# A change to a kernel

A Trainium2 kernel in raw Bass. Each change is traced through the code before it is run; then its result is given, and at the end why.

## The inputs

From the reference program:

~~~python
D_MODEL = 1024
BATCH = 1
SEQ = 1024
DEPTH = 2
DEC_BATCH = 8
DEC_SEQ = 8
PAST_LEN = 8192
PAGE_SIZE = 128
N_MIXERS = 2
N_RET_LAYERS = (DEPTH + 1) // 2
N_SSM_LAYERS = DEPTH // 2
RET_HEADS = 4
RET_DK = D_MODEL // RET_HEADS
RET_DV = 2 * RET_DK
RET_VW = RET_HEADS * RET_DV
RET_IN = 2 * RET_HEADS * RET_DK + 2 * RET_VW
SSM_DINNER = 2 * D_MODEL
SSM_HEADDIM = 64
SSM_HEADS = SSM_DINNER // SSM_HEADDIM
SSM_GROUPS = 8
SSM_DSTATE = 128
SSM_CONV = 4
SSM_CONVDIM = SSM_DINNER + 2 * SSM_GROUPS * SSM_DSTATE
SSM_IN = 2 * SSM_DINNER + 2 * SSM_GROUPS * SSM_DSTATE + SSM_HEADS
CHUNK = 128
ROPE_BASE = 10000.0
EPS = 1e-6
kernel_name = "retnet_mamba2_interleaved_decode_step"
_drawn_inputs = setup_inputs
def setup_inputs(seed: int = 0) -> dict:
    key = jax.random.key(seed)
    ks = jax.random.split(key, 24)
    nr, ns = N_RET_LAYERS, N_SSM_LAYERS
    f32 = jnp.float32
    dt0 = jnp.exp(jax.random.uniform(ks[17], (ns, SSM_HEADS), f32) * (math.log(0.1) - math.log(0.001)) + math.log(0.001))
    return {
        "x_prompt": jax.random.normal(ks[0], (BATCH, SEQ, D_MODEL), f32),
        "x_sample": jax.random.normal(ks[1], (DEC_BATCH, DEC_SEQ, D_MODEL), f32),
        "state_ret": 0.1 * jax.random.normal(ks[2], (nr, DEC_BATCH, RET_HEADS, RET_DK, RET_DV), f32),
        "state_ssm": 0.1 * jax.random.normal(ks[3], (ns, DEC_BATCH, SSM_HEADS, SSM_DSTATE, SSM_HEADDIM), f32),
        "state_conv": jax.random.normal(ks[4], (ns, DEC_BATCH, SSM_CONV - 1, SSM_CONVDIM), f32),
        "ret_norm": 1.0 + 0.02 * jax.random.normal(ks[5], (nr, D_MODEL), f32),
        "ret_w_in": jax.random.normal(ks[6], (nr, D_MODEL, RET_IN), f32) * D_MODEL ** -0.5,
        "ret_head_norm": 1.0 + 0.02 * jax.random.normal(ks[7], (nr, RET_VW), f32),
        "ret_w_out": jax.random.normal(ks[8], (nr, RET_VW, D_MODEL), f32) * RET_VW ** -0.5,
        "ssm_norm": 1.0 + 0.02 * jax.random.normal(ks[9], (ns, D_MODEL), f32),
        "ssm_w_in": jax.random.normal(ks[10], (ns, D_MODEL, SSM_IN), f32) * D_MODEL ** -0.5,
        "ssm_conv_w": jax.random.normal(ks[11], (ns, SSM_CONV, SSM_CONVDIM), f32) * SSM_CONV ** -0.5,
        "ssm_conv_b": 0.01 * jax.random.normal(ks[12], (ns, SSM_CONVDIM), f32),
        "ssm_dt_bias": dt0 + jnp.log(-jnp.expm1(-dt0)),
        "ssm_a_log": jnp.log(jax.random.uniform(ks[13], (ns, SSM_HEADS), f32, 1.0, 16.0)),
        "ssm_d": 1.0 + 0.02 * jax.random.normal(ks[14], (ns, SSM_HEADS), f32),
        "ssm_gate_norm": 1.0 + 0.02 * jax.random.normal(ks[15], (ns, SSM_DINNER), f32),
        "ssm_w_out": jax.random.normal(ks[16], (ns, SSM_DINNER, D_MODEL), f32) * SSM_DINNER ** -0.5,
        "final_norm": 1.0 + 0.02 * jax.random.normal(ks[18], (D_MODEL,), f32),
    }
def setup_inputs(seed=0):
    import zlib
    import numpy as np
    out = dict(_drawn_inputs(seed))
    spreads = {}
    factors = {'ret_head_norm': 3.385,
     'ssm_conv_b': 3.686,
     'ssm_d': 7.986,
     'ssm_gate_norm': 4.233,
     'final_norm': 2.895}
    for name, (base, spread) in spreads.items():
        noise = np.random.default_rng([zlib.crc32(name.encode()), seed]).standard_normal(out[name].shape)
        drawn = base * np.exp(spread * noise) if base else spread * noise
        out[name] = __import__('jax').numpy.asarray(drawn.astype(out[name].dtype))
    for name, factor in factors.items():
        out[name] = (out[name] * factor).astype(out[name].dtype)
    return out
~~~

## The kernel

This version passes the check below. Parts that the changes do not touch are left out, as marked.

~~~python
import numpy as np
import concourse.bass as bass
from concourse import mybir
from contextlib import ExitStack
F32 = mybir.dt.float32
F32R = mybir.dt.float32r
ALU = mybir.AluOpType
ACT = mybir.ActivationFunctionType
P = 128
D = 1024
SEQ = 1024
DB, DS = 8, 8
NS = DB * DS
T = SEQ + NS
KD = D // P
BLK = 4
TB = T // BLK
BANK = 512
NCH = SEQ // P
RH, RDK, RDV = 4, 256, 512
RIN = 2 * RH * RDK + 2 * RH * RDV
INNER = 2 * D
KI = INNER // P
SG, SHG, SDS, SHD = 8, 4, 128, 64
# ... lines 25 to 32 left out
CROWS = TAP + 1 + DB * (TAP - 1)
B = 8
def shape_constants():
# ... lines 36 to 46 left out
    rdec = np.zeros((RH, P, P + NS))
    rdec[:, :, :P] = decay
    rdec[:, :NS, P:] = decay_s / gam[:, None, None] ** (t % DS + 1)[None, None, :]
    rq = np.broadcast_to(gam[:, None, None] ** (i[None, None, :] + 1), (RH, P, P))
    rcol = np.zeros((RH, P, 5))
    rcol[:, :, 0] = gam[:, None] ** (P - 1 - i)[None, :] * scale
    rcol[:, :, 1] = gam[:, None] ** (DS - 1 - i % DS)[None, :] * scale
    rcol[:, :, 2] = (gam ** P)[:, None]
    rcol[:, :, 3] = (gam ** DS)[:, None]
    rcol[:, :, 4] = gam[:, None] ** (i % DS + 1)[None, :]
    far = -1e30
    f = np.float32
    return {
        "ident": np.eye(P, dtype=f),
        "ones": np.ones((P, P), f),
        "cos": np.cos(ang.astype(f)).astype(f),
        "sin": np.sin(ang.astype(f)).astype(f),
        "rdec": rdec.astype(f), "rq": np.ascontiguousarray(rq).astype(f),
        "rcol": rcol.astype(f),
        "seqcol_twice": (i[:, None] % NS // DS == np.arange(DB)[None, :]).astype(f),
        "seqcol": (t[:, None] // DS == np.arange(DB)[None, :]).astype(f),
        "least": np.where(i[:, None] <= i[None, :], -far, far).astype(f),
        "least_s": np.where(same & (t[:, None] <= t[None, :]), -far, far).astype(f),
        "upto": (i[:, None] <= i[None, :]).astype(f),
        "upto_s": (same & (t[:, None] <= t[None, :])).astype(f),
        "same_s": same.astype(f),
    }
def dma_wait(eng, sem, n):
    eng.wait_ge(sem, 16 * n)
# ... lines 76 to 82 stand in the diff
    NT, NH = len(TILES), len(TILES) // 2
    XB, TP = 3, 3
    ORDER = (0, 1, 2, 3, 4, 5, 6)
    ORDER_1 = (0, 2, 5, 3, 1, 4, 6)
    A11, S2, A12, S3, S1, A22, S4 = range(7)
    A21 = S4
    B11, T2, B21, T3, T1, T4, B22 = range(7)
    SPLIT = (B11, B21, B22, T3, T1, T2, T4)
    ADDED = {T1: 1, T3: 2, T2: 3, T4: 4}
    SLOT, SLOT_1 = (0, 1, 2, 3, 0, 1, 2), (0, 0, 2, 1, 2, 3, 1)
    kinds = ["copy"] * (INNER // P // 2) + ["rope"] * (RH * RDK // P) + ["gate"] * (INNER // P // 2)
    ROPE = kinds.index("rope")
    COLS = {"copy": 2 * RH * RDK // P, "rope": -2 * ROPE, "gate": 0}
    w_v = A["ret_w_in"][0, :, :].rearrange("(k p) n -> p k n", p=P)
    sample = A["x_sample"].rearrange("b s d -> (b s) d")
    with ExitStack() as ctx:
        xh = sb(ctx, "x1hi", [P, 7, KH, HT], F32R)
        with ExitStack() as c:
# ... lines 101 to 106 left out
        ident = sb(ctx, "x1ident", [P, P], F32)
# ... lines 108 to 127 left out
        x_in = [sem(f"x1_in{t}") for t in range(NT)]
        (ident_in, gain_in, eps_in, squared, log, root, normed, turned, x_raw, x_hi, x22, s1_raw, s3_raw, s2_raw, s4_raw, s_hi,
         xa, xs1, xs3, xs2, xs4, s4_hi) = (sem("x1_" + n) for n in (
             "ident_in", "gain_in", "eps_in", "squared", "log", "root", "normed", "turned", "raw", "hi", "22", "s1_raw", "s3_raw",
             "s2_raw", "s4_raw", "s_hi", "a", "s1", "s3", "s2", "s4", "s4_hi"))
        units, taken, raw_first = sem("y1_units"), sem("y1_taken"), sem("x1_raw_first")
        raw_in, raw_done, added, w_high, w_low, tables_in = (
            sem("w1_" + n) for n in ("raw_in", "raw_done", "added", "high", "low", "tables_in"))
        mm, s1_done, c11, u2_done, u3_done, u4_done, c22, c21, c12, crossed, roped, tanhed, gated = (
            sem("y1_" + n) for n in ("mm", "s1", "c11", "u2", "u3", "u4", "c22", "c21", "c12", "crossed", "roped", "tanhed", "gated"))
        stored = [sem("y1_stored0"), sem("y1_stored1")]
# ... lines 139 to 163 left out
        with nc.Block() as block:
            @block.sync
            def _(sp):
# ... lines 167 to 179 left out
                def store(u, v, s, kind):
                    for j in range(2):
# ... lines 182 to 186 left out
                        if kind == "gate":
                            sp.wait_ge(gated, 4 * u - 4 * kinds.index("gate") + 3 + j)
                        if kind == "rope":
                            chunks, rows = (x[bass.ds(u - ROPE, 1), ..., j, :] for x in qk_out)
                        else:
                            at = (0 if kind == "copy" else 4) + 2 * s + j
                            chunks, rows = (x[bass.ds(v - kinds.index(kind) // 2, 1), ..., at, :] for x in vg_out)
                        sp.dma_start(chunks.rearrange("o c p t -> p (o c) t"),
                                     C[s][:, j, 0:SEQ].rearrange("p (c t) -> p c t", t=P)).then_inc(stored[s], 16)
# ... lines 196 to 201 stand in the diff
                        sp.wait_ge(raw_done, u + 2)
                        load_raw(u + 2, kinds[u + 2] if isinstance(v, int) else kind)
                sp.dma_start(ident[:, :], A["ident"]).then_inc(ident_in, 16)
                load_x(0)
                sp.dma_start(gB[:, :], A["ret_norm"][0, :].unsqueeze(0).to_broadcast([P, D])).then_inc(gain_in, 16)
                load_x(1)
                load_x(2)
                load_raw(0, kinds[0])
                for t in range(XB, NT):
                    load_x(t)
                sp.wait_ge(raw_done, 1)
                load_raw(1, kinds[1])
                sp.wait_ge(s1_raw, 2)
                sp.dma_start(cos[:, :], A["cos"]).then_inc(tables_in, 16)
# ... lines 216 to 223 stand in the diff
                    for k in range(KH):
                        for j, (w, x) in enumerate(((wh, xh), (wh, xl), (wl, xh))):
                            last = nc.tensor.matmul(bank[:, 2 * at + i, 0:HB], w[s][:, idx, k, :],
                                                    x[:, idx, k, i * HB:(i + 1) * HB],
                                                    start=(k == 0 and j == 0), stop=(k == KH - 1 and j == 2))
                    if i == 1:
                        last.then_inc(mm, 1)
                def weights(u, idx):
                    pe.wait_ge(w_low, 7 * u + SPLIT.index(idx) + 1)
                def turn(t):
# ... lines 234 to 237 left out
                    for k in range(KD):
                        last = nc.tensor.transpose(turn_ps[t % TP][:, k * w:(k + 1) * w], xin[0:w, t % XB, k * P:(k + 1) * P],
                                                   ident[0:w, 0:w])
# ... lines 241 to 255 left out
                def first_pair():
# ... lines 257 to 273 left out
                    pe.sem_inc(mm, 7)
# ... lines 275 to 321 left out
            def _(act):
                def high(u, s, idxs):
                    for idx in idxs:
                        if idx in ADDED:
                            act.wait_ge(added, 4 * u + ADDED[idx])
                            src = wr[s][:, idx, :, :]
                        else:
                            act.wait_ge(raw_in, 32 * u + 32)
                            src = raw[:, 1 if idx == B22 else 0, slice(0, KH) if idx == B11 else slice(KH, KD), :]
                        nc.scalar.activation(wh[s][:, idx, :, :], src, ACT.Copy).then_inc(w_high, 1)
# ... lines 332 to 336 left out
                def roots(t):
# ... lines 338 to 340 left out
                    nc.scalar.activation(junk[0:w, 0:D], xin[0:w, t % XB, :], ACT.Square, accum_out=m).then_inc(squared, 1)
                    act.wait_ge(squared, t + 1)
                    nc.scalar.activation(m, m, ACT.Ln, bias=eps[0:w, 0:1], scale=1.0 / D).then_inc(log, 1)
# ... lines 344 to 359 left out
                def save_first(u):
                    act.wait_ge(mm, 7 * u + 1)
# ... lines 362 to 368 left out
                def pair(v, s, kind, prev, first, last):
# ... lines 370 to 381 left out
                    if not last:
                        act.wait_ge(mm, 7 * u)
# ... lines 384 to 417 left out
            def _(pool):
                pool.wait_ge(s2_raw, NT - NH)
                pool.wait_ge(mm, 7)
# ... lines 421 to 428 left out
            def _(dve):
# ... lines 430 to 439 left out
                def low(u, s, idxs):
                    for idx in idxs:
                        dve.wait_ge(w_high, 7 * u + SPLIT.index(idx) + 1)
# ... lines 443 to 446 left out
                        src = wr[s][:, idx, :, :] if idx in ADDED else \
                            raw[:, 1 if idx == B22 else 0, slice(0, KH) if idx == B11 else slice(KH, KD), :]
                        nc.vector.tensor_tensor(wl[s][:, idx, :, :], src, wh[s][:, idx, :, :], ALU.subtract).then_inc(w_low, 1)
                        if idx == B22:
                            dve.wait_ge(w_low, 7 * u + SPLIT.index(idx) + 1)
                            dve.sem_inc(raw_done, 1)
# ... lines 453 to 457 left out
                def low_first():
# ... lines 459 to 463 left out
                    dve.sem_inc(raw_done, 1)
# ... lines 465 to 483 left out
                def low_sum(idx, i, done, n):
                    v = block(idx, i)
                    dve.wait_ge(s_hi, n)
                    nc.vector.tensor_tensor(xl[v], xr[v], xh[v], ALU.subtract).then_inc(done, 1)
                def ready(u, at, v=None, s=None):
                    dve.wait_ge(mm, 7 * u + at)
                    if v is not None and (not isinstance(v, int) or v):
                        dve.wait_ge(stored[s], 64 * v)
# ... lines 492 to 539 left out
                def gate(u, s, n, tile, half):
                    dve.wait_ge(tanhed, 4 * u - 4 * kinds.index("gate") + n + 1)
# ... lines 542 to 606 left out
                dve.sem_inc(added, 4)
# ... lines 608 to 612 left out
                low_sum(S3, 1, xs3, 2)
                dve.wait_ge(s1_raw, 2)
                for i in range(2):
                    dve.wait_ge(s4_raw, i + 1)
                    low_sum(S2, i, xs2, 3 + i)
                dve.wait_ge(taken, 8)
                for done in (s1_done, c11, u2_done, u3_done, u4_done, c22, c21, c12):
# ... lines 620 to 641 stand in the diff
        vhi, vlo = sb(ctx, "r_vhi", [P, RDV], F32R), sb(ctx, "r_vlo", [P, RDV], F32R)
        qd = sb(ctx, "r_qd", [P, 2, NK, P], F32)
        step = 2 * NS + NS // DB
# ... lines 645 to 662 stand in the diff
        cr_ps = ps(ctx, "r_cr", [P, RDV])
# ... lines 664 to 676 stand in the diff
        def wait(eng, s, n):
            if n > 0:
                eng.wait_ge(s, n)
        def chunk_turn(t):
            h, c = divmod(t, NCH)
            return 9 * h + (c if c < 2 else c + 1)
        def samples_turn(h):
            return 9 * h + 2
        def chunk_y(t):
            h, c = divmod(t, NCH)
            return t if h == 0 else 9 * h + c - (c == 0)
        def samples_y(h):
            return 9 * h + 9 - (h == RH - 1)
        def loaded(eng, t):
            dma_wait(eng, chunk_in[t % SL], 3 * (t // SL + 1))
        def spread(at):
            first = slice(at, at + (DB - 1) * step)
            return (qm[:, :, first].rearrange("p k (b t) -> p k b t", t=step)[:, :, :, 0:OWN],
                    qm[:, :, (DB - 1) * step + at:(DB - 1) * step + at + OWN])
# ... lines 696 to 699 left out
        with nc.Block() as block:
            @block.sync
            def _(sp):
                def load_samples(h):
                    wait(sp, v_ev, samples_turn(h - 1) + 1)
                    wait(sp, k_ev, samples_turn(h - 1) + 1)
                    wait(sp, sc_ev, samples_turn(h - 1) + 1)
                    wait(sp, q_own, h)
                    for dst, src in ((qs[:, :, :], qk_in[1][h]), (kks[:, :, 0, :], qk_in[1][RH + h]),
                                     (kks[:, :, 1, :], qk_in[1][RH + h]), (vvs[:, :, 0, :], vg_in[1][h][:, 0:NV, :]),
                                     (vvs[:, :, 1, :], vg_in[1][h][:, 0:NV, :])):
                        sp.dma_start(dst, src).then_inc(samples_in, 16)
                def load_gates(h):
                    if h:
# ... lines 714 to 725 stand in the diff
                def store_gated(t):
                    h, c = divmod(t, NCH)
                    sp.wait_ge(gated, chunk_y(t) + 1)
                    sp.dma_start(g_dram[0][c][:, h * NV:(h + 1) * NV, :], gn[:, t % 2, :, :]).then_inc(g_out[t % 2], 16)
                def store_samples(h):
                    sp.wait_ge(gated, samples_y(h) + 1)
                    sp.dma_start(g_dram[1][:, h * NV:(h + 1) * NV, :], gns[:, :, :]).then_inc(g_out[2], 16)
                def store_sums(t):
                    h, c = divmod(t, NCH)
                    sp.wait_ge(ss_ev, chunk_y(t) + 1)
                    sp.dma_start(ss_dram[h:h + 1, c * P:(c + 1) * P], ssr[:, t % 2, :]).then_inc(ss_out[t % 2], 16)
# ... lines 737 to 756 stand in the diff
                    h, c = divmod(t, NCH)
                    if t >= 2:
                        load_state(t)
                    if c == 1 and h:
                        store_sums(t - 1)
                        store_samples(h - 1)
                        load_gates(h)
                    if t + SL < STEPS:
                        load_chunk(t + SL)
                    if h == RH - 1:
                        if c == 0:
                            weights.load_gain(sp)
                        for k in range(2 * c, 2 * c + 2):
                            weights.load(sp, k)
# ... lines 771 to 775 left out
                    if c == 2 and h + 1 < RH:
                        load_samples(h + 1)
                store_sums(STEPS - 1)
                store_samples(RH - 1)
                store_sample_sums(RH - 1)
# ... lines 781 to 785 left out
            def _(pe):
                dma_wait(pe, early, 3)
                def turn(n, sums, kT_in, vT_in):
                    wait(pe, v_ev, n)
                    for k in range(NV):
                        last = nc.tensor.transpose(v_ps[:, k * P:(k + 1) * P], vT_in(k), ident[:, :])
                    last.then_inc(v_t, 1)
                    wait(pe, k_ev, n)
                    wait(pe, sc_ev, n)
# ... lines 795 to 797 left out
                    last.then_inc(k_t, 1)
# ... lines 799 to 801 left out
                def turn_samples(h, sums):
                    dma_wait(pe, samples_in, 5 * (h + 1))
                    turn(samples_turn(h), sums, lambda k: kks[:, k, :, :].rearrange("p a t -> p (a t)"),
                         lambda k: vvs[:, k, :, :].rearrange("p a t -> p (a t)"))
                def scores(n, sums, qT_in, kT_in, r):
                    pe.wait_ge(k_ev, n + 1)
                    wait(pe, sc_ev, n)
# ... lines 809 to 812 left out
                    last.then_inc(sc_mm, 1)
                def chunk_scores(t, sums):
                    scores(chunk_turn(t), sums, qk[:, t % SL, 0:NK, :], qk[:, t % SL, NK:2 * NK, :], P)
                def squares(m, r, turned, scored):
                    pe.wait_ge(k_ev, turned)
                    pe.wait_ge(sc_ev, scored)
                    pe.wait_ge(sq_sum, m + 1)
                    wait(pe, ss_ev, m)
                    nc.tensor.matmul(ss_ps[:, 0:r], ones[:, :], sq[:, 0, 0:r], start=True, stop=True).then_inc(ss_mm, 1)
                def sample(x):
                    h, c = divmod(x, NCH)
                    pe.wait_ge(s_low, x + 1)
                    if c == 0:
                        pe.wait_ge(q_own, h + 1)
# ... lines 827 to 832 left out
                    if c == 0:
                        pe.wait_ge(sc_ev, samples_turn(h) + 1)
                        pe.wait_ge(v_ev, samples_turn(h) + 1)
# ... lines 836 to 850 left out
                def states(t):
                    n = chunk_turn(t)
                    pe.wait_ge(k_ev, n + 1)
                    pe.wait_ge(v_ev, n + 1)
# ... lines 855 to 859 left out
                def chunk_rows(t):
                    h, c = divmod(t, NCH)
                    pe.wait_ge(sc_ev, chunk_turn(t) + 1)
                    wait(pe, gated, chunk_y(t))
                    if c:
                        pe.wait_ge(q_dec, 7 * h + c)
# ... lines 866 to 875 left out
                dma_wait(pe, consts, 3)
                pe.wait_ge(zeroed, 2)
                pe.wait_ge(paired, 1)
# ... lines 879 to 910 left out
            def _(act):
                dma_wait(act, early, 3)
                def prepare(t):
                    h, n = t // NCH, chunk_turn(t)
                    if t >= 2:
                        act.wait_ge(y_mm, chunk_y(t - 2) + 1)
                    act.wait_ge(v_t, n + 1)
                    nc.scalar.activation(v[:, t % 2, :], v_ps[:, :], ACT.Copy).then_inc(v_ev, 1)
                    act.wait_ge(k_t, n + 1)
                    nc.scalar.activation(kt[:, t % 2, :], k_ps[:, :], ACT.Copy, scale=rcol[:, h, 0:1]).then_inc(k_ev, 1)
                def samples_by_tokens(h):
                    n = samples_turn(h)
                    act.wait_ge(v_t, n + 1)
                    nc.scalar.activation(vs, v_ps[0:NS, :], ACT.Copy)
                    nc.scalar.activation(vhi[:, :], v_ps[:, :], ACT.Copy).then_inc(v_ev, 1)
                    act.wait_ge(k_t, n + 1)
                    nc.scalar.activation(ktf, k_ps[NS:P, :], ACT.Copy, scale=rcol[NS:P, h, 1:2])
                    nc.scalar.activation(kts[:, :], k_ps[:, :], ACT.Copy, scale=rcol[:, h, 1:2]).then_inc(k_ev, 1)
                def queries_high(h):
                    dma_wait(act, samples_in, 5 * (h + 1))
                    wait(act, cr_mm, NCH * h)
                    for hi, src in zip(spread(0), by_sequence()):
                        last = nc.scalar.activation(hi, src, ACT.Copy)
                    last.then_inc(q_hi, 1)
                def state_high(x):
                    dma_wait(act, state_in[x % 2], x // 2 + 1)
                    wait(act, cr_mm, x)
                    nc.scalar.activation(s_hi, s_in[:, x % 2, :, :], ACT.Copy).then_inc(s_high, 1)
                def own(x):
                    act.wait_ge(halves, 2 * (x // NCH + 1))
                    wait(act, sb_mm, x - 1)
                    nc.scalar.activation(ktm[:, x % 2, :], kts[:, :], ACT.Copy,
                                         scale=seqcol[:, x % NCH:x % NCH + 1]).then_inc(k_own, 1)
# ... lines 944 to 949 stand in the diff
                    if t >= 2:
                        dma_wait(act, ss_out[t % 2], t // 2)
                    nc.scalar.activation(ssr[:, t % 2, :], ss_ps[0:1, :], ACT.Copy).then_inc(ss_ev, 1)
                def take_sample_sums(h):
                    act.wait_ge(ss_mm, samples_y(h) + 1)
                    if h:
                        dma_wait(act, ss_out[2], h)
                    nc.scalar.activation(ssr[:, 2, 0:NS], ss_ps[0:1, 0:NS], ACT.Copy).then_inc(ss_ev, 1)
                def take_cross(h):
# ... lines 959 to 961 left out
                    nc.scalar.activation(crs[:, :], cr_ps[:, :], ACT.Copy, scale=rcol[:, h, 4:5]).then_inc(cr_ev, 1)
                def store_sample(x):
                    act.wait_ge(sb_add, x + 1)
                    act.dma_start(head_rows(O["ret_sample"][:, x % NCH], x // NCH), s_out[:, x % 2, :, :]).then_inc(state_out[x % 2], 16)
                def store_state(h):
                    act.wait_ge(st_add, NCH * (h + 1))
                    act.dma_start(head_rows(O["ret_prompt"][:, 0], h), S[:, :, :]).then_inc(S_out, 16)
                prepare(0)
                dma_wait(act, consts, 3)
                act.wait_ge(zeroed, 2)
                for t in range(STEPS):
                    h, c = divmod(t, NCH)
# ... lines 974 to 1015 left out
                dma_wait(act, S_out, RH)
            @block.gpsimd
            def _(pool):
                dma_wait(pool, consts, 3)
# ... lines 1020 to 1025 left out
                def prepare(t):
                    h, c = divmod(t, NCH)
                    if c:
                        loaded(pool, t)
                        if t >= 2:
                            pool.wait_ge(y_mm, chunk_y(t - 2) + 1)
                        nc.gpsimd.tensor_tensor(qd[:, t % 2, :, :], qk[:, t % SL, 0:NK, :],
                                                rq[:, h:h + 1, :].to_broadcast([P, NK, P]), ALU.mult).then_inc(q_dec, 1)
                def queries_low(h):
                    pool.wait_ge(q_hi, h + 1)
                    for lo, hi, src in zip(spread(NS), spread(0), by_sequence()):
                        last = nc.gpsimd.tensor_tensor(lo, src, hi, ALU.subtract)
                    last.then_inc(q_own, 1)
                nc.gpsimd.memset(vlo[NS:P, :].bitcast(F32), 0.0).then_inc(zeroed, 1)
                pool.wait_ge(zeroed, 1)
                nc.gpsimd.memset(qm[:, :, :].bitcast(F32), 0.0).then_inc(zeroed, 1)
                pool.wait_ge(zeroed, 2)
# ... lines 1043 to 1053 left out
            def _(dve):
                dma_wait(dve, early, 3)
                def decay_scores(n, h, dst, c0, r):
                    dve.wait_ge(sc_mm, n + 1)
                    nc.vector.tensor_tensor(dst, sc_ps[0:r, 0:r], rdec[0:r, h, c0:c0 + r], ALU.mult).then_inc(sc_ev, 1)
                def chunk_decay(t):
                    decay_scores(chunk_turn(t), t // NCH, sc[:, t % 2, :], 0, P)
                def gate(t):
                    dve.wait_ge(squared, chunk_y(t) + 1)
# ... lines 1063 to 1065 left out
                    nc.vector.tensor_tensor(gn[:, t % 2, :, :], y_ps[:, :, :], vg[:, t % SL, NV:2 * NV, :], ALU.mult).then_inc(gated, 1)
                def gate_samples(h):
# ... lines 1068 to 1070 left out
                    dma_wait(dve, gates_in, h + 1)
# ... lines 1072 to 1081 left out
                def first_state(t):
                    dve.wait_ge(st_mm, t + 1)
                    if t:
                        dma_wait(dve, S_out, t // NCH)
                    nc.vector.tensor_copy(S[:, :, :], st_ps[:, :, :]).then_inc(st_add, 1)
                def next_state(t):
                    dve.wait_ge(st_mm, t + 1)
                    dve.wait_ge(y_mm, chunk_y(t) + 1)
# ... lines 1090 to 1092 left out
                def sample_halves(h):
                    n = samples_turn(h)
                    dve.wait_ge(v_ev, n + 1)
                    nc.vector.tensor_tensor(vlo[0:NS, :], vs, vhi[0:NS, :], ALU.subtract).then_inc(halves, 1)
                    dve.wait_ge(k_ev, n + 1)
                    nc.vector.tensor_tensor(kts[NS:P, :], ktf, kts[NS:P, :], ALU.subtract).then_inc(halves, 1)
                chunk_decay(0)
                nc.vector.tensor_tensor(pairs[:, :], ident[:, 0:NS], ident[:, NS:P], ALU.add).then_inc(paired, 1)
                dma_wait(dve, consts, 3)
# ... lines 1102 to 1127 left out
def phase_ssd(nc, sb, ps, sem, A, O, room, xn_dram, params, rows_dram, dtail, lnb, etot, etot_s, g_dram, ss_dram, weights, stale):
# ... lines 1129 to 1133 left out
    H, NT = SHEADS, NCH + 1
# ... lines 1135 to 1138 left out
    with ExitStack() as ctx:
        SL = 4
        DH = 2
        hi, lo, raw, whi, wlo, mid, th, zb_even = room
# ... lines 1143 to 1145 left out
        ident, ones = sb(ctx, "s_ident", [P, P], F32), sb(ctx, "s_ones", [P, P], F32)
# ... lines 1147 to 1149 left out
        seqcol = sb(ctx, "s_seqcol", [NS, DB], F32)
# ... lines 1151 to 1191 left out
        x_in = [sem(f"d_x_in{b}") for b in range(BLK)]
        x_high, x_low, c_in, c_turned, c_taken, d_loaded, d_high, d_low, mm, step, clamped, tr, trd, sums, rows_out = (
            sem("d_" + x) for x in ("x_high", "x_low", "c_in", "c_turned", "c_taken", "loaded", "high", "low", "mm", "step",
# ... lines 1195 to 1200 left out
        q = {n: sem("s_" + n) for n in names}
        early, consts, passed, zeroed = sem("s_early"), sem("s_consts"), sem("s_passed"), sem("s_zeroed")
        tails_turned, tails_taken, tails_stored = sem("s_tails_turned"), sem("s_tails_taken"), sem("s_tails_stored")
# ... lines 1204 to 1239 left out
        with nc.Block() as block:
            @block.sync
            def _(sp):
# ... lines 1243 to 1245 left out
                def load_sums(g, c, dst, s):
                    src = rows_dram[bass.ds(g * SHG, SHG), cols(c)]
                    sp.dma_start(dst, src.unsqueeze(0).to_broadcast([P, SHG, width(c)])).then_inc(s, 16)
                def load_chunk(g, c, used):
                    held(sp, q["gated"], used + B, passed)
                    load_sums(g, c, cr[:, c % SL, :, :], q[f"in{c % SL}"])
# ... lines 1252 to 1255 left out
                def load_state(g, c, used):
                    held(sp, q["s_mid"], used + B, passed)
                    held(sp, q["sb_mm"], used + B, passed)
                    src = A["state_ssm"][0, c, bass.ds(g * SHG, SHG), :, :]
# ... lines 1260 to 1533 left out
            def _(act):
# ... lines 1535 to 1538 left out
                def evacuate(G, S, par, order=None):
                    j, b = S // BLK, S % BLK
                    n = S if order is None else order
                    src = pr_ps[:, n % 2, 0:TB]
# ... lines 1543 to 1691 left out
                def conv_rows():
                    for i in range(2):
                        act.wait_ge(c_turned, i + 1)
                        src = tk[:, i, 0:per * CROWS].rearrange("p (k r) -> p k r", r=CROWS)
# ... lines 1696 to 1780 left out
            def _(pool):
# ... lines 1782 to 1792 left out
                def gate(g, c, par):
# ... lines 1794 to 1804 left out
                def before_conv(G, j):
                    held(pool, q["taps"], ZS * G + j - 1 + B, passed)
                    held(pool, q["tails"], ZS * G + j - 1 + B, passed)
                    nc.gpsimd.tensor_copy(sample_cols(j % 2)[:, :, 0:TAP - 1], params[:, bass.ds(channel(G, j), 1), TAP + 1:CROWS
                                          ].rearrange("p o (b t) -> p (o b) t", b=DB)).then_inc(q["pre"], 1)
                def keep_tails(G, j, units=None):
# ... lines 1811 to 1814 left out
                    nc.gpsimd.tensor_copy(tails[:, bass.ds(m, 1), TAP - 1:CTAIL].rearrange(
                        "p o (b t) -> p (o b) t", b=DB), sample_cols(j % 2)[:, :, DS:]).then_inc(q["tails"], 1)
# ... lines 1817 to 1852 left out
                for s in range(2):
                    nc.gpsimd.memset(mid[:, s, 0:TAP - 1], 0.0).then_inc(zeroed, 1)
# ... lines 1855 to 1864 left out
                nc.gpsimd.memset(bm[NS:P, :, :], 0.0).then_inc(zeroed, 1)
                nc.gpsimd.memset(vts[NS:P, :, :], 0.0).then_inc(zeroed, 1)
                nc.gpsimd.memset(decs[NS:P, :, :], 0.0).then_inc(zeroed, 1)
                pool.wait_ge(zeroed, 5)
                for s in range(2):
                    nc.gpsimd.memset(xtok[:, s, :], 0.0).then_inc(zeroed, 1)
                nc.gpsimd.memset(xtoks[:, :], 0.0).then_inc(zeroed, 1)
                pool.wait_ge(zeroed, 8)
# ... lines 1873 to 1884 left out
            def _(dve):
# ... lines 1886 to 1936 left out
                def decay_scores(g, c, dst):
                    n, r = prep(g, c), width(c)
                    dve.wait_ge(q["dec"], n + 1 + B)
                    dve.wait_ge(q["sc_mm"], n + 1 + B)
# ... lines 1941 to 1960 left out
                def sample_state(g, c):
# ... lines 1962 to 1964 left out
                    dve.wait_ge(q[f"stored{s}"], 16 * (4 * g + c // 2) + B)
# ... lines 1966 to 2018 left out
                def steps_by_tokens():
                    for i, dst in enumerate((dt_tok, la)):
                        dve.wait_ge(tr, i + 1)
                        src = tk[:, i, 0:NT * H].rearrange("p (c h) -> p c h", h=H)
                        nc.vector.tensor_copy(dst[:, 0:NCH, :], src[:, 0:NCH, :])
                        nc.vector.tensor_copy(dst[0:NS, NCH, :], src[0:NS, NCH, :]).then_inc(trd, 1)
                    dve.wait_ge(trd, 4)
                    nc.vector.tensor_tensor(lam[:, :, :], dseq[:, :].unsqueeze(2).to_broadcast([NS, DB, H]),
                                            la[0:NS, NCH, :].unsqueeze(1).to_broadcast([NS, DB, H]), ALU.mult).then_inc(trd, 1)
# ... lines 2028 to 2074 left out
                dma_wait(dve, early, 1)
                chunk_mask(0, 0)
                decay_scores(0, 0, dec[:, 0, :, :])
                dma_wait(dve, consts, 4)
                dve.wait_ge(zeroed, 8)
                group(0, 0)
                with dve.Fori(0, 2) as i:
                    group(2 * i + 1, 1)
                    group(2 * i + 2, 0)
                group(5, 1)
                group(6, 0, beyond=False)
# ... lines 2086 to 2091 stand in the diff
    def load_gain(eng):
        eng.dma_start(hn[:, :], gain.rearrange("(k p) -> p k", p=P), allow_slow_non_contiguous=True).then_inc(hn_in, 16)
    def load(eng, k):
        eng.dma_start(raw[:, k, :], w[k * P:(k + 1) * P, :]).then_inc(w_in[k], 16)
    def high(act, k):
        if k == 0:
            dma_wait(act, hn_in, 1)
        dma_wait(act, w_in[k], 1)
        nc.scalar.activation(whi[:, k, :], raw[:, k, :], ACT.Copy, scale=hn[:, k:k + 1]).then_inc(high_done, 1)
    def low(dve, k):
# ... lines 2102 to 2104 left out
        nc.vector.scalar_tensor_tensor(wlo[:, k, :], raw[:, k, :], hn[:, k:k + 1], whi[:, k, :],
                                       ALU.mult, ALU.subtract).then_inc(low_done, 1)
    parts = Weights()
    parts.load_gain, parts.load, parts.high, parts.low = load_gain, load, high, low
    return parts
def phase_mix(nc, sb, ps, sem, tag, A, whi, wlo, NG, scale, g_dram, ss_dram, resid, gain, stale, h_dram=None,
              turned_dram=None, y=None):
    NT, PARTS, KP = NCH + 1, 4, KI // 4
    per = KI // NG
    rows = [P if t < NCH else NS for t in range(NT)]
    halves = [slice(i * BANK, (i + 1) * BANK) for i in range(D // BANK)]
    with ExitStack() as ctx:
# ... lines 2117 to 2123 left out
        ident = sb(ctx, tag + "ident", [P, P], F32)
# ... lines 2125 to 2128 left out
        g_in = [[sem(f"{tag}g_in{s}{i}") for i in range(PARTS)] for s in range(2)]
        ss_in, res_in, h_out, x_out = ([sem(f"{tag}{n}{s}") for s in range(2)] for n in ("ss_in", "res_in", "h_out", "x_out"))
        consts, ready, g_log, g_root, scaled, hi_done, lo_done, mm, added, squared, log, root, normed, turned, xT_done = (
            sem(tag + n) for n in ("consts", "ready", "g_log", "g_root", "scaled", "hi_done", "lo_done", "mm", "added",
# ... lines 2133 to 2139 left out
        with nc.Block() as block:
            @block.sync
            def _(sp):
# ... lines 2143 to 2147 left out
                def load_sums(t):
                    if t >= 2:
                        sp.wait_ge(scaled, part(t - 2, PARTS - 1))
                    src = ss_dram[:, t * P:t * P + rows[t]].unsqueeze(0).to_broadcast([P, NG, rows[t]])
                    sp.dma_start(ri[:, t % 2, :, 0:rows[t]], src).then_inc(ss_in[t % 2], 16)
# ... lines 2153 to 2169 left out
                for t in range(2):
# ... lines 2171 to 2174 left out
                    if t == 0:
                        sp.dma_start(gB[:, :], gain.unsqueeze(0).to_broadcast([P, D])).then_inc(consts, 16)
                        sp.dma_start(ident[:, :], A["ident"]).then_inc(consts, 16)
# ... lines 2178 to 2193 left out
            def _(pe):
# ... lines 2195 to 2201 left out
                def turn(t):
                    r = rows[t]
                    pe.wait_ge(normed, t + 1)
                    if t == 0:
                        dma_wait(pe, consts, 2)
# ... lines 2207 to 2212 left out
                for t in range(NT):
                    if t >= 2:
                        pe.wait_ge(added, t - 1)
                    for i in range(PARTS):
# ... lines 2217 to 2219 left out
                        if i == PARTS - 1:
                            last.then_inc(mm, 1)
# ... lines 2222 to 2226 left out
            def _(act):
# ... lines 2228 to 2235 left out
                def high(t, i):
                    act.wait_ge(scaled, part(t, i))
                    if t >= 2 and i == 0:
                        act.wait_ge(mm, t - 1)
# ... lines 2240 to 2246 left out
                for t in range(NT):
# ... lines 2248 to 2259 left out
                    nc.scalar.activation(ms[0:r, t:t + 1], ms[0:r, t:t + 1], ACT.Ln, bias=eps[0:r, 0:1],
                                         scale=1.0 / D).then_inc(log, 1)
# ... lines 2262 to 2273 left out
            def _(dve):
# ... lines 2275 to 2291 left out
                dma_wait(dve, consts, 2)
                for t in range(NT):
                    r = rows[t]
                    dve.wait_ge(mm, t + 1)
# ... lines 2296 to 2309 left out
_OUTS = [("y_prompt", (1, SEQ, D)), ("y_sample", (DB, DS, D)),
         ("ret_prompt", (1, 1, RH, RDK, RDV)), ("ret_sample", (1, DB, RH, RDK, RDV)),
         ("ssm_prompt", (1, 1, SHEADS, SDS, SHD)), ("ssm_sample", (1, DB, SHEADS, SDS, SHD)),
         ("conv_prompt", (1, 1, TAP - 1, CONVDIM)), ("conv_sample", (1, DB, TAP - 1, CONVDIM))]
def program(nc, A, O):
    with ExitStack() as top:
        def sb(ctx, name, shape, dt):
            return ctx.enter_context(nc.sbuf_tensor(name, shape, dt))
        def ps(ctx, name, shape):
            return ctx.enter_context(nc.psum_tensor(name, shape, F32))
        in_use = []
        def sem(name):
            in_use.append(nc.alloc_semaphore(name=name))
            return in_use[-1]
        def finished():
            stale = list(in_use)
            in_use.clear()
            return stale
        def release(stale):
            for x in stale:
                nc.release_semaphore(x)
        def scratch(name, shape):
            return nc.dram_tensor(name, shape, F32, kind="Internal").ap()
        h1_dram, xn_dram = scratch("h1", (T, D)), scratch("xn2T", (D, T))
        g1_dram, g2_dram = ((scratch(x, (NCH, P, KI, P)), scratch(x + "s", (P, KI, NS))) for x in ("g1T", "g2T"))
        ss1_dram, ss2_dram = scratch("ss1", (RH, T)), scratch("ss2", (SG, T))
# ... lines 2336 to 2342 stand in the diff
            whi = sb(c, "w2hi", [P, KI, D], F32R)
            with ExitStack() as c1:
                raw = sb(c1, "w2raw", [P, KI, D], F32)
# ... lines 2346 to 2353 stand in the diff
                      tokens(A["x_prompt"], A["x_sample"]), A["ssm_norm"][0, :], before, h_dram=h1_dram, turned_dram=xn_dram)
        release(before)
        rows_dram = scratch("sums", (SHEADS, T))
        with ExitStack() as keep:
            dtail, lnb = (sb(keep, x, [P, NCH + 1, SHEADS], F32) for x in ("dtail", "lnb"))
            etot = sb(keep, "etot", [P, NCH, SHEADS], F32)
            etot_s = sb(keep, "etot_s", [P, DB, SHEADS], F32)
            steps = (dtail, lnb, etot, etot_s)
            params = sb(keep, "params", [P, CONVDIM // P, CROWS], F32)
            hn = sb(keep, "hn4", [P, KI], F32)
            with ExitStack() as c:
# ... lines 2365 to 2369 left out
            with ExitStack() as c:
                whi = sb(c, "w4hi", [P, KI, D], F32R)
                with ExitStack() as c1:
                    raw = sb(c1, "w4raw", [P, KI, D], F32)
                wlo = sb(c, "w4lo", [P, KI, D], F32R)
                before = finished()
                weights = split_weights(nc, sem, "w4", A["ssm_w_out"][0, :, :], A["ssm_gate_norm"][0, :], hn, raw, whi, wlo)
                with ExitStack() as c1:
                    sb(c1, "room_rest", [P, 2 * KD * T + 6 * KD * P + 3 * CINW + zw - 2 * KI * D], F32)
                    phase_ssd(nc, sb, ps, sem, A, O, shared, xn_dram, params, rows_dram, *steps, g2_dram, ss2_dram, weights, before)
                release(before)
                phase_mix(nc, sb, ps, sem, "p4", A, whi, wlo, SG, 1.0 / (INNER // SG), g2_dram, ss2_dram,
                          lambda t: h1_dram[P * t:min(P * t + P, T), :], A["final_norm"], [],
                          y=tokens(O["y_prompt"], O["y_sample"]))
def kernel(**inputs):
# ... lines 2385 to 2388 left out
    A = {n: nc.dram_tensor(f"in_{n}", arrays[f"in_{n}"].shape, F32, kind="ExternalInput").ap() for n in _INS}
    for n, a in shape_constants().items():
        arrays[f"const_{n}"] = a
        A[n] = nc.dram_tensor(f"const_{n}", a.shape, F32, kind="ExternalInput").ap()
    O = {n: nc.dram_tensor(f"out_{n}", s, F32, kind="ExternalOutput").ap() for n, s in _OUTS}
# ... lines 2394 to 2396 left out
~~~

## The check

Each version is built for the chip and then run in the instruction-level simulator with its race detector on. The run must end, and the outputs must be finite and agree with the reference within bounds. A version can fail by a data race, a semaphore race, a deadlock, NaN or inf, wrong values, a read of memory that it has not written, or a refusal by the build. The simulator fills memory that was never written with NaN and refuses most reads of bytes that still belong to an earlier tile.

## Change 1, to the kernel above

~~~diff
--- before.py
+++ after.py
@@ -76,7 +76,7 @@
 def held(eng, sem, value, passed):
     eng.wait_ge(sem, value)
     eng.sem_inc(passed, 1)
-def phase_heads(nc, sb, ps, sem, A, qk_out, vg_out):
+def phase_heads(nc, sb, ps, sem, A, qk_out, vg_out, first_loads):
     PAIRS, KH, HT = RIN // P // 2, KD // 2, T // 2
     HB = HT // 2
     TILES = [(h, P * j, min(P, HT - P * j)) for h in range(2) for j in range((HT + P - 1) // P)]
@@ -196,6 +196,14 @@
                         sp.dma_start(rows.rearrange("o p t -> p (o t)"), C[s][:, j, SEQ:T]).then_inc(stored[s], 16)
                 def pair(v, s, kind, prev, first, last):
                     u = 2 * v + s
+                    if last:
+                        done = kinds.index("gate") // 2 + 1
+                        dma_wait(sp, stored[0], 4 * done)
+                        dma_wait(sp, stored[1], 4 * done)
+                        sp.wait_ge(mm, 7 * u)
+                        first_loads.constants(sp)
+                        for t in range(3):
+                            first_loads.chunk(sp, t)
                     if not first:
                         store(u - 1, v - 1 + s, 1 - s, prev)
                     if not isinstance(v, int) or u + 2 < PAIRS:
@@ -216,8 +224,7 @@
                 sp.dma_start(sin[:, :], A["sin"]).then_inc(tables_in, 16)
                 over_pairs(sp, pair)
                 store(PAIRS - 1, PAIRS // 2 - 1, 1, "gate")
-                for s in range(2):
-                    dma_wait(sp, stored[s], 2 * PAIRS)
+                first_loads.rows_out = [(stored[s], 2 * PAIRS) for s in range(2)]
             @block.tensor
             def _(pe):
                 def part(s, idx, i, at):
@@ -620,22 +627,24 @@
                     dve.sem_inc(done, 1)
                 over_pairs(dve, pair)
                 finish_last(PAIRS - 1, 1, "gate")
-def phase_retention(nc, sb, ps, sem, A, O, qk_in, vg_in, g_dram, ss_dram, weights, spare, stale):
+def phase_retention(nc, sb, ps, sem, A, O, qk_in, vg_in, g_dram, ss_dram, weights, spare, first_loads, stale):
     NV = RDV // P
     NK = RDK // P
     STEPS = RH * NCH
     with ExitStack() as ctx:
-        SL = 4
-        qk = sb(ctx, "r_qk", [P, SL, 2 * NK, P], F32)
-        vg = sb(ctx, "r_vg", [P, SL, 2 * NV, P], F32)
+        SL = first_loads.SL
+        qk, vg, ident, ones, rdec, rq, rcol, seqcol = first_loads.tiles
         qs, gs = sb(ctx, "r_qs", [P, NK, NS], F32), sb(ctx, "r_gs", [P, NV, NS], F32)
         kks, vvs = sb(ctx, "r_kks", [P, NK, 2, NS], F32), sb(ctx, "r_vvs", [P, NV, 2, NS], F32)
+        kts = sb(ctx, "r_kts", [P, RDK], F32R)
+        scs = sb(ctx, "r_scs", [NS, NS], F32)
+        pairs = sb(ctx, "r_pairs", [P, NS], F32)
+        sb(ctx, "r_first", [P, first_loads.words], F32)
         S = sb(ctx, "r_S", [P, NK, RDV], F32)
         s_in = sb(ctx, "r_sin", [P, 2, NK, RDV], F32)
         s_out = sb(ctx, "r_sout", [P, 2, NK, RDV], F32)
         kt = sb(ctx, "r_kt", [P, 2, RDK], F32)
         v = sb(ctx, "r_v", [P, 2, RDV], F32)
-        kts = sb(ctx, "r_kts", [P, RDK], F32R)
         ktm = sb(ctx, "r_ktm", [P, 2, RDK], F32R)
         vs_ktf = sb(ctx, "r_vs_ktf", [P, RDV], F32)
         vs, ktf = vs_ktf[0:NS, :], vs_ktf[NS:P, 0:RDK]
@@ -645,18 +654,10 @@
         qm = sb(ctx, "r_qm", [P, NK, DB * P], F32R)
         s_hi, s_lo = (spare[:, i, :].rearrange("p (k v) -> p k v", k=NK) for i in range(2))
         sc = sb(ctx, "r_sc", [P, 2, P], F32)
-        scs = sb(ctx, "r_scs", [NS, NS], F32)
         crs = sb(ctx, "r_crs", [P, RDV], F32)
-        pairs = sb(ctx, "r_pairs", [P, NS], F32)
         sq = sb(ctx, "r_sq", [P, NV, P], F32)
         gn, gns = sb(ctx, "r_gn", [P, 2, NV, P], F32), sb(ctx, "r_gns", [P, NV, NS], F32)
         ssr = sb(ctx, "r_ssr", [1, 3, P], F32)
-        rdec = sb(ctx, "r_dec", [P, RH, P + NS], F32)
-        rq = sb(ctx, "r_rq", [P, RH, P], F32)
-        rcol = sb(ctx, "r_col", [P, RH, 5], F32)
-        seqcol = sb(ctx, "r_seqcol", [P, DB], F32)
-        ident = sb(ctx, "r_ident", [P, P], F32)
-        ones = sb(ctx, "r_ones", [P, P], F32)
         misc = ps(ctx, "r_misc", [P, BANK])
         v_ps = ps(ctx, "r_vps", [P, BANK])
         y_ps = ps(ctx, "r_y", [P, NV, P])
@@ -664,13 +665,13 @@
         st_ps = ps(ctx, "r_st", [P, NK, RDV])
         sb_ps = ps(ctx, "r_sb", [P, NK, RDV])
         k_ps, sc_ps, ss_ps = misc[:, 0:RDK], misc[:, RDK:RDK + P], misc[:, RDK + P:RDK + 2 * P]
-        chunk_in = [sem(f"r_in{i}") for i in range(SL)]
+        chunk_in, early, consts = first_loads.chunk_in, first_loads.early, first_loads.consts
         state_in, state_out = ([sem(f"r_{n}{i}") for i in range(2)] for n in ("sin", "stored"))
         g_out, ss_out = ([sem(f"r_{n}{i}") for i in range(3)] for n in ("g_out", "ss_out"))
-        (early, consts, zeroed, paired, samples_in, gates_in, S_out, k_t, v_t, sc_mm, k_ev, v_ev, sc_ev, q_dec, q_hi, q_own,
+        (rows_out, zeroed, paired, samples_in, gates_in, S_out, k_t, v_t, sc_mm, k_ev, v_ev, sc_ev, q_dec, q_hi, q_own,
          y_mm, squared, sq_half, sq_sum, gated, ss_mm, ss_ev, st_mm, st_add, s_high, s_low, cr_mm, cr_ev, k_own, halves,
          sb_mm, sb_add) = (sem("r_" + n) for n in (
-             "early", "consts", "zeroed", "paired", "samples_in", "gates_in", "S_out", "k_t", "v_t", "sc_mm", "k_ev", "v_ev",
+             "rows_out", "zeroed", "paired", "samples_in", "gates_in", "S_out", "k_t", "v_t", "sc_mm", "k_ev", "v_ev",
              "sc_ev", "q_dec", "q_hi", "q_own", "y_mm", "squared", "sq_half", "sq_sum", "gated", "ss_mm", "ss_ev", "st_mm",
              "st_add", "s_high", "s_low", "cr_mm", "cr_ev", "k_own", "halves", "sb_mm", "sb_add"))
         OWN = NS // DB
@@ -714,12 +715,9 @@
                         sp.wait_ge(gated, samples_y(h - 1) + 1)
                     sp.dma_start(gs[:, :, :], vg_in[1][h][:, NV:2 * NV, :]).then_inc(gates_in, 16)
                 def load_chunk(t):
-                    h, c = divmod(t, NCH)
                     if t >= SL:
                         sp.wait_ge(gated, chunk_y(t - SL) + 1)
-                    for dst, src in ((qk[:, t % SL, 0:NK, :], qk_in[0][h]), (qk[:, t % SL, NK:2 * NK, :], qk_in[0][RH + h]),
-                                     (vg[:, t % SL, :, :], vg_in[0][h])):
-                        sp.dma_start(dst, src[c]).then_inc(chunk_in[t % SL], 16)
+                    first_loads.chunk(sp, t)
                 def load_state(x):
                     wait(sp, sb_add, x - 1)
                     sp.dma_start(s_in[:, x % 2, :, :], head_rows(A["state_ret"][:, x % NCH], x // NCH)).then_inc(state_in[x % 2], 16)
@@ -737,20 +735,14 @@
                 def store_sample_sums(h):
                     sp.wait_ge(ss_ev, samples_y(h) + 1)
                     sp.dma_start(ss_dram[h:h + 1, SEQ:T], ssr[:, 2, 0:NS]).then_inc(ss_out[2], 16)
-                for dst, src in ((ident, A["ident"]), (rcol, A["rcol"].rearrange("h p n -> p h n")),
-                                 (rdec, A["rdec"].rearrange("h p n -> p h n"))):
-                    sp.dma_start(dst[:], src).then_inc(early, 16)
-                load_chunk(0)
-                for dst, src in ((rq, A["rq"].rearrange("h p n -> p h n")), (ones, A["ones"]),
-                                 (seqcol, A["seqcol_twice"])):
-                    sp.dma_start(dst[:], src).then_inc(consts, 16)
-                load_chunk(1)
                 load_samples(0)
-                load_gates(0)
                 load_state(0)
                 load_state(1)
-                load_chunk(2)
                 load_chunk(3)
+                load_gates(0)
+                for done, n in first_loads.rows_out:
+                    dma_wait(sp, done, n)
+                sp.sem_inc(rows_out, 1)
                 for x in stale:
                     sp.sem_clear(x)
                 for t in range(STEPS):
@@ -944,6 +936,8 @@
                 def square(m, r):
                     act.wait_ge(y_mm, m + 1)
                     wait(act, ss_mm, m)
+                    if m == chunk_y(0):
+                        act.wait_ge(rows_out, 1)
                     nc.scalar.activation(sq[:, :, 0:r], y_ps[:, :, 0:r], ACT.Square).then_inc(squared, 1)
                 def take_sums(t):
                     act.wait_ge(ss_mm, chunk_y(t) + 1)
@@ -2086,6 +2080,34 @@
                 group(7, 1, more=False)
 class Weights:
     pass
+class FirstLoads:
+    pass
+def first_loads_of(nc, sb, A, qk_in, vg_in):
+    NK, NV, SL = RDK // P, RDV // P, 4
+    with ExitStack() as c:
+        sb(c, "room_first", [P, 2 * KI * D + KI + 1536], F32)
+        ident, ones = sb(c, "r_ident", [P, P], F32), sb(c, "r_ones", [P, P], F32)
+        rdec, rq = sb(c, "r_dec", [P, RH, P + NS], F32), sb(c, "r_rq", [P, RH, P], F32)
+        rcol, seqcol = sb(c, "r_col", [P, RH, 8], F32), sb(c, "r_seqcol", [P, DB], F32)
+        qk, vg = sb(c, "r_qk", [P, SL, 2 * NK, P], F32), sb(c, "r_vg", [P, SL, 2 * NV, P], F32)
+    chunk_in = [nc.alloc_semaphore(name=f"r_in{i}") for i in range(SL)]
+    early, consts = (nc.alloc_semaphore(name="r_" + n) for n in ("early", "consts"))
+    def constants(sp):
+        for dst, src in ((ident, A["ident"]), (rdec, A["rdec"].rearrange("h p n -> p h n"))):
+            sp.dma_start(dst[:], src).then_inc(early, 16)
+        sp.dma_start(rcol[:, :, 0:5], A["rcol"].rearrange("h p n -> p h n")).then_inc(early, 16)
+        for dst, src in ((rq, A["rq"].rearrange("h p n -> p h n")), (ones, A["ones"]), (seqcol, A["seqcol_twice"])):
+            sp.dma_start(dst[:], src).then_inc(consts, 16)
+    def chunk(sp, t):
+        h, c = divmod(t, NCH)
+        for dst, src in ((qk[:, t % SL, 0:NK, :], qk_in[0][h]), (qk[:, t % SL, NK:2 * NK, :], qk_in[0][RH + h]),
+                         (vg[:, t % SL, :, :], vg_in[0][h])):
+            sp.dma_start(dst, src[c]).then_inc(chunk_in[t % SL], 16)
+    parts = FirstLoads()
+    parts.SL, parts.words = SL, SL * (2 * NK + 2 * NV) * P + 2 * P + RH * (2 * P + NS) + RH * 8 + DB
+    parts.tiles, parts.chunk_in, parts.early, parts.consts = (qk, vg, ident, ones, rdec, rq, rcol, seqcol), chunk_in, early, consts
+    parts.constants, parts.chunk = constants, chunk
+    return parts
 def split_weights(nc, sem, tag, w, gain, hn, raw, whi, wlo):
     w_in = [sem(f"{tag}w_in{k}") for k in range(KI)]
     hn_in, high_done, low_done = sem(tag + "hn_in"), sem(tag + "w_high"), sem(tag + "w_low")
@@ -2336,7 +2358,8 @@
         NK, NV = RDK // P, RDV // P
         qk_dram = scratch("ret_qk", (2 * RH, NCH, P, NK, P)), scratch("ret_qks", (2 * RH, P, NK, NS))
         vg_dram = scratch("ret_vg", (RH, NCH, P, 2 * NV, P)), scratch("ret_vgs", (RH, P, 2 * NV, NS))
-        phase_heads(nc, sb, ps, sem, A, qk_dram, vg_dram)
+        first_loads = first_loads_of(nc, sb, A, qk_dram, vg_dram)
+        phase_heads(nc, sb, ps, sem, A, qk_dram, vg_dram, first_loads)
         def tokens(prompt, sample):
             return lambda t: prompt[0, P * t:P * t + P, :] if t < NCH else sample.rearrange("b s d -> (b s) d")
         with ExitStack() as c:
@@ -2346,8 +2369,9 @@
             wlo = sb(c, "w2lo", [P, KI, D], F32R)
             hn = sb(c, "hn2", [P, KI], F32)
             before = finished()
+            in_use.extend(first_loads.chunk_in + [first_loads.early, first_loads.consts])
             weights = split_weights(nc, sem, "w2", A["ret_w_out"][0, :, :], A["ret_head_norm"][0, :], hn, raw, whi, wlo)
-            phase_retention(nc, sb, ps, sem, A, O, qk_dram, vg_dram, g1_dram, ss1_dram, weights, whi[:, KI - 2:KI, :], before)
+            phase_retention(nc, sb, ps, sem, A, O, qk_dram, vg_dram, g1_dram, ss1_dram, weights, whi[:, KI - 2:KI, :], first_loads, before)
             release(before)
             before = finished()
             phase_mix(nc, sb, ps, sem, "p2", A, whi, wlo, RH, 4.0 / RDV, g1_dram, ss1_dram,
~~~

### Trace

1. Hunks in order.
 - `phase_heads` takes `first_loads`.
 - SP `pair` gains, on `last`, waits on `stored[0]`, `stored[1]` and `mm`, then six constant DMAs and chunks 0 to 2.
 - The final waits on `stored` become a list, `rows_out`.
 - Retention takes its tiles from `first_loads`, moves `kts`, `scs`, `pairs` forward and reserves `r_first`.
 - `chunk_in`, `early`, `consts` come from outside; a semaphore `rows_out` is new.
 - `load_chunk` calls `first_loads.chunk`.
 - The SP prologue drops the early loads, waits on the old stores and raises `rows_out`.
 - ACT `square` waits on `rows_out` at its first call.
 - `first_loads_of` places tiles after a room; `rcol` grows from 5 to 8 columns.
 - `program` creates the object and adds six semaphores to `in_use`.

2. Do the two sets of addresses agree? In `first_loads_of` the room is 2·16·1024 + 16 + 1536 = 34320 words = 137280 bytes. In retention `whi` and `wlo` take 131072 bytes (`raw` has been released, and `wlo` takes its place) and `hn` takes 64. Then `qs` 512, `gs` 1024, `kks` 1024, `vvs` 2048, `kts` 1024, `scs` 256, `pairs` 256 make 6144. The sum is 137280. The early tiles in words are 128 + 128 + 768 + 512 + 32 + 8 + 2048 + 4096 = 7720; `words` is 6144 + 256 + 1280 + 32 + 8 = 7720. Every size is a multiple of 32 bytes. `r_first` therefore covers exactly 137280 to 168160.

3. Does retention still fit? After 168160: `S` 4096, `s_in` 8192, `s_out` 8192, `kt` 2048, `v` 4096, `ktm` 2048, `vs_ktf` 2048, `vhi` and `vlo` 4096, `qd` 2048, `qm` 8192, `sc` 1024, `crs` 2048, `sq` 2048, `gn` 4096, `gns` 1024, `ssr` 1536. The end is 224992. The former sum is 224944, or 48 bytes less, since only `rcol` grew (80 to 128). The Trainium skill's SBUF page gives 229376 active bytes per partition, with a scratch reserve that the passing sum already exceeds. Growth of 48 bytes leaves the sum below the active size.

4. Are DRAM rows read before they are stored? `PAIRS` = 24; kinds are 8 copy, 8 rope, 8 gate; the gate index is 16. `done` = 9. Each unit issues 4 stores on its slot's semaphore, so the waits are for 576. Slot 0 counts units 0, 2, ..., 16; slot 1 counts 1, 3, ..., 17. Chunks 0 to 2 of head 0 read q and k (rope units 8 to 15), v (units 0 and 1) and gates (units 16 and 17, `at` = 4 to 7). All lie within those nine units per slot.

5. Could stores of unit 18 fill the count while unit 16 is in flight? The Trainium skill's DMA page warns of exactly that for transfers sharing a semaphore. DVE `ready` has `dve.wait_ge(stored[s], 64 * v)`; for unit 18, v = 9 and the value is 576. Unit 18's C data is produced only after units 0 to 16 have landed, so its stores cannot have started. The same holds for slot 1 and unit 19.

6. Can SP hang in that pair? With u = 23, stores up to unit 21 were issued by earlier pairs, 44 each on both slots, so 576 is reached. `mm` must reach 161, meaning units 0 to 22. Unit 22's weights were loaded in pair 20; its C slot needs stores through unit 20, issued in pair 21. Nothing awaits store 22 first. The `over_pairs` body is left out; the name `last` and its other uses fit only the final unit.

7. Do the early DMAs overwrite live heads data? The destination lies within 137280 to 168160. `xh` takes 7·4·544·4 = 60928 bytes; the sizes and order of the other heads buffers stand in lines 101 to 127, left out. The wait `mm >= 161` releases what unit 22's matmuls read, such as the slot-0 weights, while unit 23 uses slot 1. Whether the range holds only such bytes cannot be read from the print, and no printed line shows a clash.

8. Do the outstanding C stores clash with retention writes? Stores of units 22 and 23 may be in flight when the block ends, since the SP waits moved. SP waits for 48 DMAs on each slot, 12 units by 4, then `sp.sem_inc(rows_out, 1)`. ACT's first `square` has m = 0 = `chunk_y(0)` and waits for 1. From step 3, `sq`, `gn`, `gns`, `ssr` run from 216288 to 224992, which is 8704 bytes, exactly one C slot of 2·1088 words. `gn` and `gns` follow `squared`, and `ssr` follows the sums of those, so all are behind the wait. Other early writes (`qm`, `sc`, `kt`, `s_in`) are not behind it; C's address and slot order are left out, so the question stays open without printed evidence of overlap.

9. Semaphores: `early` receives three DMAs (`ident`, `rdec`, `rcol`) and `consts` three, matching the waits of 3. Each chunk adds 3 to its `chunk_in`, matching `loaded`. The six were allocated outside `sem`, so `before = finished()` omits them and the `stale` clears leave them alone; `in_use.extend` then passes them on to the later release. `stored` is cleared only after SP has waited for its full count.

10. New reads: `rcol` columns 5 to 7 are never written, and the users read columns 0 to 4 only. `load_samples(0)`, `load_chunk(3)` and `load_gates(0)` read head 0 rows, covered by SP's earlier waits of 576. Later heads' chunks start at t = 8, issued after the full waits. `load_samples(0)` waits on nothing at h = 0, its values being nonpositive or zero. The prologue needs nothing from ACT, so `rows_out` makes no cycle. Operands are plain DMAs from SP without a cast, legal there.

11. Weighing: counts, addresses and orderings agree, and the byte match of 8704 speaks for a worked-out layout. The riskiest access is the early DMA within 137280 to 168160 during unit 23, which `sp.wait_ge(mm, 7 * u)` closes if the hidden layout is as that wait implies. Next is the late C store beside early retention writes, guarded for `sq` onward by `rows_out`. The forecast is a pass, with a race as the main alternative.

Verdict before the run: it passes the check (chance of passing: 72 in 100).

### Result

The version passed the check. It also gave the right result on a Trainium2 chip.

## Why change 1 passed

A near version read memory that it had not written, or went out of bounds:

~~~text
RuntimeError: Attempt to read data for sbuf tensor r_ident (id: 7) accessed memory that's potentially conflicting with
  - r_pairs (line 2336, 
~~~

From that version to this one:

~~~diff
--- before.py
+++ after.py
@@ -669,8 +669,8 @@
         state_in, state_out = ([sem(f"r_{n}{i}") for i in range(2)] for n in ("sin", "stored"))
         g_out, ss_out = ([sem(f"r_{n}{i}") for i in range(3)] for n in ("g_out", "ss_out"))
-        (zeroed, paired, samples_in, gates_in, S_out, k_t, v_t, sc_mm, k_ev, v_ev, sc_ev, q_dec, q_hi, q_own,
+        (rows_out, zeroed, paired, samples_in, gates_in, S_out, k_t, v_t, sc_mm, k_ev, v_ev, sc_ev, q_dec, q_hi, q_own,
          y_mm, squared, sq_half, sq_sum, gated, ss_mm, ss_ev, st_mm, st_add, s_high, s_low, cr_mm, cr_ev, k_own, halves,
          sb_mm, sb_add) = (sem("r_" + n) for n in (
-             "zeroed", "paired", "samples_in", "gates_in", "S_out", "k_t", "v_t", "sc_mm", "k_ev", "v_ev",
+             "rows_out", "zeroed", "paired", "samples_in", "gates_in", "S_out", "k_t", "v_t", "sc_mm", "k_ev", "v_ev",
              "sc_ev", "q_dec", "q_hi", "q_own", "y_mm", "squared", "sq_half", "sq_sum", "gated", "ss_mm", "ss_ev", "st_mm",
              "st_add", "s_high", "s_low", "cr_mm", "cr_ev", "k_own", "halves", "sb_mm", "sb_add"))
@@ -743,4 +743,5 @@
                 for done, n in first_loads.rows_out:
                     dma_wait(sp, done, n)
+                sp.sem_inc(rows_out, 1)
                 for x in stale:
                     sp.sem_clear(x)
@@ -936,4 +937,6 @@
                     act.wait_ge(y_mm, m + 1)
                     wait(act, ss_mm, m)
+                    if m == chunk_y(0):
+                        act.wait_ge(rows_out, 1)
                     nc.scalar.activation(sq[:, :, 0:r], y_ps[:, :, 0:r], ACT.Square).then_inc(squared, 1)
                 def take_sums(t):
@@ -2083,5 +2086,5 @@
     NK, NV, SL = RDK // P, RDV // P, 4
     with ExitStack() as c:
-        sb(c, "room_first", [P, 2 * KI * D + 1536], F32)
+        sb(c, "room_first", [P, 2 * KI * D + KI + 1536], F32)
         ident, ones = sb(c, "r_ident", [P, P], F32), sb(c, "r_ones", [P, P], F32)
         rdec, rq = sb(c, "r_dec", [P, RH, P + NS], F32), sb(c, "r_rq", [P, RH, P], F32)
~~~

The change places one set of buffers twice: `first_loads_of` fixes the early tiles behind `room_first`, and retention keeps the same bytes free with `r_first`. It breaks if the two starts differ.

Retention lays `whi` and `wlo` (131072 bytes), `hn` (64) and 6144 bytes from `qs` to `pairs` first, so `r_first` starts at 137280. The line `sb(c, "room_first", [P, 2 * KI * D + KI + 1536], F32)` gives 34320 words, also 137280.

The near version left out `KI`, the 16 words of `hn`. Its room was 34304 words, so `r_ident` began at 137216, while `r_pairs` occupied 137024 to 137280. The 64 shared bytes match the message, which names a read of `r_ident` conflicting with `r_pairs`. The deciding rule comes from that message: the checker refuses most reads of a tensor's bytes that another tensor has written since.

The near version also lacked the semaphore `rows_out` (it already had the list `first_loads.rows_out`). The message does not show that as a failure. In the passing code `act.wait_ge(rows_out, 1)` holds `sq` behind the last stores out of the earlier phase; no run of a version lacking only this wait is shown.

The trace in hindsight. The forecast was right. Step 2 decided it: both layouts start at 137280 and the reserve is 7720 words, ending at 168160; recounted, these hold, as do 224992, 576, 161 and 8704.



Steps 7 and 8 rested on left-out lines: the layout of the earlier phase's buffers, and the place of its `C` slots. Step 5's callers of `ready`, and the body of `over_pairs` in step 6, are left out too. The pass settles both open doubts for the simulator: no clash of the early loads with live data, and none of the late stores with retention's first writes. The chip run gave the right result, which is its own evidence. No second fault was claimed.

To carry over. When loads are moved ahead of a phase by fixing their tiles behind a filler, add up in bytes everything that the later phase lays before them, small vectors such as `hn` included, and compare it with the filler.
